# A change to a kernel

A Trainium2 kernel in Tile. Each change is traced through the code before it is run; then its result is given, and at the end why.

## The inputs

From the reference program:

~~~python
D_MODEL = 1024
BATCH = 1
SEQ = 256
DEPTH = 1
GRID_W = 64
CTX_LEN = 256
HEAD_DIM = 64
NA_HEADS = 8
NA_WIN_R = 8
NA_WIN_C = 16
GQA_HEADS = 8
GQA_KV_HEADS = 2
Q_BLOCK = 128
ROPE_THETA = 10000.0
N_EXPERTS = 32
TOP_K = 4
D_FF = D_MODEL
SWIGLU_LIMIT = 7.0
SWIGLU_ALPHA = 1.702
EXPERT_BLOCK = 128
NORM_EPS = 1e-6
NA_WIDTH = NA_HEADS * HEAD_DIM
GQA_WIDTH = GQA_HEADS * HEAD_DIM
GQA_KV_WIDTH = GQA_KV_HEADS * HEAD_DIM
IN_SPLITS = (NA_WIDTH, NA_WIDTH, GQA_KV_WIDTH, GQA_KV_WIDTH, NA_WIDTH, GQA_WIDTH, D_MODEL, D_MODEL)
KV_COLS = 2 * NA_WIDTH + 2 * GQA_KV_WIDTH
IN_COLS = sum(IN_SPLITS)
CHUNK = 64
GLA_HEADS = 4
GLA_DK = 64
GLA_DV = 128
GLA_LOWRANK = 16
GLA_TAU = 16.0
FOX_HEADS = 8
FOX_HD = 64
D_FF_2 = 2816
CONV_W = 3
EPS = 1e-6
GLA_WIDTH = GLA_HEADS * GLA_DV
FOX_WIDTH = FOX_HEADS * FOX_HD
IN_COLS_2 = sum(IN_SPLITS_2)
IN_OFFSETS = tuple(int(v) for v in np.cumsum(IN_SPLITS_2)[:-1])
_drawn_inputs = setup_inputs
def setup_inputs(seed=0):
    out = dict(first_inputs(seed))
    for name, value in second_inputs(seed + 1).items():
        if name != "x":
            out[name + "_2"] = value
    return out
def setup_inputs(seed=0):
    import zlib
    import numpy as np
    out = dict(_drawn_inputs(seed))
    spreads = {}
    factors = {'g_post_ffn': 2.977,
     'rpb': 3.609,
     'g_qnorm': 4.543,
     'g_knorm': 4.834,
     'b_router': 2.822,
     'b_gu': 6.633,
     'b_dn': 8.0,
     'norm_mix_g_2': 3.873,
     'gla_alpha_b_2': 3.783,
     'gla_out_norm_g_2': 8.0,
     'fox_q_norm_g_2': 8.0,
     'fox_k_norm_g_2': 8.0,
     'gate_b_2': 3.987,
     'norm_ffn_g_2': 12.512,
     'conv_b_2': 17.303,
     'norm_final_g_2': 7.811}
    for name, (base, spread) in spreads.items():
        noise = np.random.default_rng([zlib.crc32(name.encode()), seed]).standard_normal(out[name].shape)
        drawn = base * np.exp(spread * noise) if base else spread * noise
        out[name] = __import__('jax').numpy.asarray(drawn.astype(out[name].dtype))
    for name, factor in factors.items():
        out[name] = (out[name] * factor).astype(out[name].dtype)
    return out
~~~

## The kernel

This version passes the check below. Parts that the changes do not touch are left out, as marked.

~~~python
import math
from contextlib import ExitStack
from itertools import chain
import concourse.bass as bass
import concourse.tile as tile
from concourse import mybir
from concourse.masks import make_identity
from concourse._compat import with_exitstack
F32 = mybir.dt.float32
F32R = mybir.dt.float32r
BF16 = mybir.dt.bfloat16
I32 = mybir.dt.int32
# ... lines 13 to 20 left out
D = 1024
KD = D // P
T = 256
NT = T // P
# ... lines 25 to 62 left out
        for key in keys:
# ... lines 64 to 73 left out
        whole = math.prod(shape[1:]) * mybir.dt.size(dtype) % LINE == 0
        pool = self.large if self.at.setdefault(tag or name, whole) else self.small
        return pool.tile(shape, dtype, tag=tag or name, name=name, **more)
class Halves:
    def __init__(self, pool, dtype, tags, name):
        self.tiles = [pool.tile([P, KD // 2, T], dtype, tag=tags[n], name=f"{name}{n}") for n in range(2)]
    def __getitem__(self, at):
        p, k, t = at
        if isinstance(k, slice):
            return self.tiles[2 * k.start // KD][p, :, t]
        return self.tiles[2 * k // KD][p, k % (KD // 2), t]
def run(steps):
    for _ in steps:
        pass
def weave(main, steps, side, n):
    done = 0
    for u, _ in enumerate(main):
        while done * steps < n * (u + 1) and u < steps:
            next(side, None)
            done += 1
@with_exitstack
def kernel_body(ctx: ExitStack, tc: tile.TileContext, i: dict, out: bass.AP, dbg=None, upto=99, n_experts=NE):
    nc = tc.nc
    ctx.enter_context(tc.manual_schedule())
    def show(name, ap):
        if dbg is not None and name in dbg:
            nc.gpsimd.dma_start(out=dbg[name], in_=ap)
    const = Lined(ctx, tc, name="const", bufs=1, fill=96)
    whi = Lined(ctx, tc, name="whi", bufs=2)
    wring = Lined(ctx, tc, name="wring", bufs=RING, fill=64)
    dpool = ctx.enter_context(tc.tile_pool(name="dpool", bufs=1, space=DRAM))
    ring = Ring(nc)
    w_mod = i["w_mod"][0]
    w_in = i["w_in"][0]
    wmr = w_mod.rearrange("(p k) c -> k p c", k=KD)
    def add_mod(g, ks=range(KD)):
        for k in ks:
            ring.add(("mod", g, k), [P, 2048], wmr[k, :, g * 2048 : (g + 1) * 2048])
    def add_cols(key, w, c0, cols, first=0):
        wv = w.rearrange("(k p) c -> p k c", p=P)
        for g in range(first, cols // 256):
            ring.add((key, g), [P, KD, 256], wv[:, :, c0 + g * 256 : c0 + (g + 1) * 256])
    def add_out(key, w, g):
        ring.add((key, g), [P, 4, 512], w.rearrange("(k p) c -> p k c", p=P)[:, :, g * 512 : (g + 1) * 512])
    wm0 = w_mod.rearrange("(p k) c -> p k c", k=KD)
    for c in range(2):
        for n in range(4):
            c0 = n % 2 * D + c * 512
            ring.add(("mod", c, n, 0), [P, 4, 512], wm0[:, n // 2 * 4 : n // 2 * 4 + 4, c0 : c0 + 512])
        if c == 0:
# ... lines 124 to 130 stand in the diff
        ring.add(("ga", g), [P, KD, 256], wg[:, :, 2304 + g * 256 : 2560 + g * 256])
        add_mod(1, range(2 * g, min(2 * g + 2, 7)))
    for g in range(4):
        ring.add(("gb", g), [P, KD, 256], wg[:, :, 3328 + g * 256 : 3584 + g * 256])
        add_mod(*((1, (7,)), (2, (0, 1)), (2, (2, 3)), (2, (4,)))[g])
    for g in range(2):
        add_out("woa", i["w_out_a"][0], g)
        add_mod(2, ((5, 6), (7,))[g])
    for g in range(2):
        add_out("wob", i["w_out_b"][0], g)
    add_cols("wo", i["w_o"][0], 0, D)
    for e in range(n_experts):
        for k in range(KD):
            ring.add(("gu", e, k), [P, 2048], i["w_gu"][0, e, k * P : (k + 1) * P, :])
        for k in range(4):
            ring.add(("dn", e, k), [P, 2, D], i["w_dn"][0, e, 2 * k * P : (2 * k + 2) * P, :].rearrange("(k p) c -> p k c", p=P))
    n_moe = len(ring.plan)
    w_in2 = i["w_in_2"][0]
    for key, c0, cols in (("fq", 1552, 512), ("fk", 2064, 512), ("fv", 2576, 512), ("gv", 512, 512), ("gqk", 0, 512), ("gr", 1024, 512),
                          ("gg", 3096, 1024), ("gf", 4120, 1024)):
        add_cols(key, w_in2, c0, cols)
    for key in ("w_fox_branch_2", "w_gla_branch_2"):
        for g in range(2):
            add_out(key, i[key][0], g)
    add_cols("wo2", i["w_out_2"][0], 0, D)
    wup = i["w_up_2"][0].rearrange("(k p) c -> p k c", p=P)
    wdn = i["w_down_2"][0].rearrange("(k p) c -> p k c", p=P)
    NG = DFF2 // 256
    for g in range(NG + 1):
        for n, key in enumerate(("ua", "uv")):
            if g < NG:
                ring.add((key, g), [P, KD, 256], wup[:, :, n * DFF2 + g * 256 : n * DFF2 + (g + 1) * 256])
        if g:
            ring.add(("wd", g - 1), [P, 2, D], wdn[:, 2 * g - 2 : 2 * g, :])
    x_sb = const.tile([P, NT, D], F32, tag="x_sb", name="x_sb")
    ident = const.tile([P, P], F32, name="ident")
    mhalf = const.tile([P, 16], F32, name="mhalf")
    nc.vector.memset(mhalf, -0.5)
    w_tok = const.tile([P, NT, NE], F32, name="w_tok")
    place = const.tile([P, NT, NE], F32, tag="place", name="place")
    counts = const.tile([P, NE], I32, name="counts")
    iota_f = const.tile([P, T], F32, name="iota_f")
    pick = const.tile([32 * 3, NE], BF16, name="pick")
    colT = const.tile([P, P], F32, name="colT")
    moe = ExitStack()
    mid = Lined(moe, tc, name="mid", bufs=1)
    short = ExitStack()
    early = Lined(short, tc, name="early", bufs=1)
    wide = ExitStack()
    pw_ = Lined(wide, tc, name="wide", bufs=1, fill=32, side="right")
# ... lines 181 to 217 left out
    h_f = [pool.tile([P, KD, T], F32, tag=tag, name=f"h_f{tag}") for pool, tag in ((early, "qp"), (mid, "va"))]
    def squares(n):
        junk = early.tile([P, D], F32, tag="bias", name=f"junk{n}")
        nc.scalar.activation(out=junk, in_=(x_sb, ctx_sb)[n // 2][:, n % 2, :], func=AF.Square, accum_out=sums[:, n : n + 1])
# ... lines 222 to 275 left out
    bias_t = early.tile([P, 8, 6, 64], F32, tag="bias", name="bias_t")
# ... lines 277 to 297 left out
    def position_bias():
        bias_r = [pp.tile([P, 24, 64], F32, tag=tag, name=f"bias_r{tag}") for tag in ("qb", "kvqb")]
# ... lines 300 to 310 left out
    def expert_biases():
# ... lines 312 to 314 left out
        for r in range(3):
# ... lines 316 to 318 left out
            if r < 2:
                nc.vector.tensor_tensor(out=bf[:, 0:768], in0=bf[:, 0:768], in1=sl[:, 0:768], op=ALU.subtract)
            nc.gpsimd.dma_start(out=bgu_dr[32 * r : 32 * r + 32, :].rearrange("e (q c) -> (e q) c", q=4), in_=sl[:, 0:512])
            nc.gpsimd.dma_start(out=bdn_dr[32 * r : 32 * r + 32, :].rearrange("e (q c) -> (e q) c", q=4), in_=sl[:, 512:768])
    dense_keys = [key for key, _, _ in ring.plan if key[0] not in ("mod", "gu", "dn")]
    splits, ahead_of = {}, [0, 0]
    def split_steps(lows):
        n, end = ahead_of
        if n == end or dense_keys[n] not in ring.tiles:
            return
        key = dense_keys[n]
# ... lines 330 to 334 left out
        for q in range(4):
            wq, hq, lq = (a[:, 512 * q : 512 * q + 512] for a in flat)
            nc.scalar.copy(hq, wq)
            def low(eng=nc.vector, q=q, wq=wq, hq=hq, lq=lq):
                eng.tensor_tensor(out=lq, in0=wq, in1=hq.bitcast(F32), op=ALU.subtract)
                if q == 3:
                    ring.done(key)
            if lows is None:
                low()
            else:
                lows.append(low)
            if q == 3:
                splits[key] = (hi, lo)
                ahead_of[0] += 1
            yield q == 3
    under_way, in_use = [], []
    def split_next(steps=4, lows=None):
        for _ in range(steps):
            if ahead_of[0] >= ahead_of[1]:
                return
            if not under_way:
                if len(splits) + len(in_use) > 1:
                    return
                under_way.append(split_steps(lows))
            if next(under_way[0], True):
                under_way.clear()
    def load_split(key, steps=4):
        while key not in splits:
            split_next(1)
        hi, lo = splits.pop(key)
        in_use[:] = [key]
        split_next(steps)
        def at(k, c0, c1):
            return hi[:, k, c0:c1], lo[:, k, c0:c1]
        return at
    later = []
    def run_later():
        todo = later[:]
        later.clear()
        for f in todo:
            f()
    def mm3(ps, a, b, first, last):
        (ah, al), (bh, bl) = a, b
        nc.tensor.matmul(ps, ah, bh, start=first, stop=False)
        nc.tensor.matmul(ps, ah, bl, start=False, stop=False)
        nc.tensor.matmul(ps, al, bh, start=False, stop=last)
    def dense_T(key, cols, acts, emit, spread=False, first=0):
        for g in range(first, cols // 256):
            w = load_split((key, g), 2 if spread else 4)
            for b in range(2):
                ps = ps_a.tile([P, 512], F32, tag="a", name=f"ps_{key}_{g}_{b}")
                for n, (hi, lo) in enumerate(acts):
                    for k in range(KD):
                        mm3(ps[:, n * T : (n + 1) * T], w(k, b * P, (b + 1) * P), (hi[:, k, :], lo[:, k, :]), k == 0, k == KD - 1)
                        if spread and k == KD // 2 - 1:
                            split_next(1)
                            yield
                emit(2 * g + b, ps[:, : len(acts) * T])
                split_next(1 if spread else 2)
                yield
    def dense_tok(key, cols, acts, emit, order=None, spread=False):
        w = {}
        for g, t in order or [(g, t) for g in range(cols // 256) for t in range(NT * len(acts))]:
# ... lines 398 to 405 left out
            split_next(2)
            run_later()
            yield
    ahead_of[1] = dense_keys.index(("fq", 0))
# ... lines 410 to 429 left out
    def modulated_low(r, k, eng):
        hi, lo = (h[:, k, :] for h in h_hl[r])
        eng.tensor_tensor(out=lo, in0=h_f[r][:, k, :], in1=hi.bitcast(F32), op=ALU.subtract)
# ... lines 433 to 450 left out
    run(first_products(0))
# ... lines 452 to 466 left out
    def attention(name, q_of, kT, v_of, tiles, bias, out_of):
# ... lines 468 to 479 left out
        def likely(u, ps):
# ... lines 481 to 483 left out
            if bias is not None:
                bias(h, t, ps)
            nc.vector.tensor_reduce(out=mx[:, 0:1], in_=ps[:, :n], axis=AX.X, op=ALU.max, negate=True)
            pr = pp.tile([P, 512], F32, tag="pr", name=f"p_{name}{u}", bufs=3)
            nc.scalar.activation(out=pr[:, :n], in_=ps[:, :n], func=AF.Exp, bias=mx[:, 0:1], accum_out=mx[:, 1:2])
# ... lines 489 to 508 left out
        def values(j):
            po = ps_a.tile([P, 512], F32, tag="a", name=f"o_{name}{j}")
            for kt in range(tiles(NT - 1)):
                c0 = min(t for t in range(NT) if tiles(t) > kt) * P
                for e in range(2):
                    nc.tensor.matmul(po[64 * e : 64 * e + 64, c0:T], v_of(2 * j + e, kt), pts[2 * j + e][:, kt, c0:],
                                     start=(kt == 0), stop=(kt == tiles(NT - 1) - 1))
            del pts[2 * j], pts[2 * j + 1]
            o_hi, o_lo = out_of()
            nc.scalar.copy(o_hi[:, j, :], po[:, 0:T])
            nc.vector.tensor_tensor(out=o_lo[:, j, :], in0=po[:, 0:T], in1=o_hi[:, j, :].bitcast(F32), op=ALU.subtract)
# ... lines 520 to 536 left out
    v_a = mid.tile([P, 4, 512], F32, tag="va", name="v_a")
# ... lines 538 to 554 left out
    next(beside)
    for b in first_products(1):
        if b == 0:
            split_next()
        emit_q(b, ps_q[b][:, :T])
    for n, _ in enumerate(dense_T("qa", 512, [h_x], emit_q, first=1)):
# ... lines 561 to 563 left out
    for n, _ in enumerate(dense_T("ka", 512, [h_x, h_c], lambda cb, ps: nc.scalar.copy(kT_a[:, cb, :], ps))):
        for _ in range(2 if n else 0):
            next(beside, None)
    v_steps = dense_tok("va", 512, [h_x, h_c], lambda t, c, ps: nc.scalar.copy(v_a[:, t, c], ps))
    for _ in range(6):
        next(v_steps)
        next(beside, None)
    run(beside)
    kvqb = pp.tile([P, 2, 4, 256], F32, tag="kvqb", name="kvqb")
    kvb = kvqb[:, 0]
    qb = kvqb[:, 1].rearrange("p (t a) c -> p t (a c)", t=NT)
# ... lines 575 to 585 left out
    nc.gpsimd.tensor_tensor(out=w24l, in0=w24, in1=w24h.bitcast(F32), op=ALU.subtract)
    q_b = pp.tile([P, 4, T], F32, tag="qb", name="q_b")
# ... lines 588 to 618 left out
    def positions():
        for t in range(4):
            src = kvb[:, t, 0:P].rearrange("p (h d) -> p h d", d=HD)
# ... lines 622 to 637 left out
        for t in range(NT):
            qn = roped(qb[:, t, :].rearrange("p (h d) -> p h d", d=HD), 8, t, 0, f"q{t}",
# ... lines 640 to 649 left out
    def mod_rows():
        mrows = mid.tile([P, 4, 512], F32, tag="va", name="mrows")
# ... lines 652 to 657 left out
    def mods():
# ... lines 659 to 672 left out
        for g in (1, 2):
# ... lines 674 to 685 left out
            else:
                finish(2, row)
                ring.widen(mid, "va", 1, n_moe)
            yield
    mod_steps = mods()
    def side_a():
        yield from v_steps
        yield from dense_tok("kvb", 256, [h_x, h_c], lambda t, c, ps: nc.scalar.copy(kvb[:, t, c], ps))
        turns = positions()
        for _ in dense_tok("qb", 512, [h_x], lambda t, c, ps: nc.scalar.copy(qb[:, t, c], ps)):
            next(turns)
            yield
        for n, _ in enumerate(dense_T("ga", D, [h_x], gate(tga))):
            next(turns, None)
            if n < 7:
                next(mod_steps)
            yield
        run(turns)
# ... lines 704 to 709 left out
    run(side)
# ... lines 711 to 716 left out
    def merge(key, o, gate, then, spread=False):
        for g in range(2):
            w = load_split((key, g), 2 if spread else 4)
            for c2 in range(2):
                for b in range(2):
# ... lines 722 to 729 left out
                    split_next(1)
                    yield
    def both(ga, gb, yh, yl):
        def then(c):
            nc.vector.tensor_tensor(out=gb[:, c, :], in0=gb[:, c, :], in1=ga[:, c, :], op=ALU.add)
            nc.scalar.copy(yh[:, c, :], gb[:, c, :])
            nc.gpsimd.tensor_tensor(out=yl[:, c, :], in0=gb[:, c, :], in1=yh[:, c, :].bitcast(F32), op=ALU.subtract)
        return then
    def side_b():
        next(mod_steps)
# ... lines 740 to 742 left out
        for gen in (dense_T("gb", D, [h_x], gate(tgb), spread=True), merge("woa", o_of(0), tga, None, spread=True)):
            for n, _ in enumerate(gen):
                if n % 2:
                    next(mod_steps, None)
# ... lines 747 to 750 left out
    weave(attention("b", lambda h, t: q_b[half(h), h // 2, t * P : (t + 1) * P], lambda h: kT_b[half(h), h // 4, :],
                    lambda h, kt: kvb[:, kt, P + (h // 4) * HD : P + (h // 4 + 1) * HD], lambda t: 4, None, lambda: o_of(1)), 18, side, 25)
    run(side)
# ... lines 754 to 760 left out
    run(merge("wob", o_of(1), tgb, both(tga, tgb, *y_hl)))
    att.close()
    more = Lined(moe, tc, name="more", bufs=MORE)
    ring.widen(more, "ring", MORE, n_moe)
    ring.pump()
    emoe = ExitStack()
    mp0 = Lined(emoe, tc, name="moe0", bufs=1)
    pw = [mp0.tile([P, NT, 3 * CAP], F32, name=f"pw{n}") for n in range(2)]
    nc.gpsimd.memset(pw[1], 0.0)
    btab = mp0.tile([96, 3 * D], BF16, name="btab")
    nc.gpsimd.dma_start(out=btab[:, 0 : 2 * D], in_=bgu_dr)
    nc.gpsimd.dma_start(out=btab[:, 2 * D :], in_=bdn_dr)
    def select(e, blk, name):
        slots = iota_f[:, blk * CAP : (blk + 1) * CAP]
        one = mp0.tile([P, NT, CAP], BF16, tag="one" + name[0], name=f"one{name}", bufs=2 if name[0] == "e" else 1)
        for t in range(NT):
            nc.vector.tensor_scalar(out=one[:, t, :], in0=slots, scalar1=place[:, t, e : e + 1], scalar2=None, op0=ALU.is_equal)
        return one
    mix = ExitStack()
    pp = Lined(mix, tc, name="mix", bufs=1)
    h2 = const.tile([P, NT, D], F32, tag="hy", name="h2")
    h2T = pp.tile([P, KD, T], F32, name="h2T")
    ysum = pp.tile([P, NT, 4], F32, name="ysum")
    yr = pp.tile([P, NT, 4], F32, name="yr")
    halves = [slice(0, 512), slice(512, 1024)]
    fold = pp.tile([P, NE], F32, name="fold")
    nc.vector.tensor_reduce(out=fold, in_=ident.rearrange("p (q e) -> p e q", e=NE), axis=AX.X, op=ALU.add)
    parts = mp0.tile([P, NT, 3, D], BF16, name="parts")
    def residual(t):
        nc.vector.tensor_reduce(out=yr[:, t, 0:1], in_=ysum[:, t], axis=AX.X, op=ALU.add)
        rstd_of(yr[:, t, 0:1], yr[:, t, 0:1], 1, 1.0 / D, 4.0 * EPS)
        yield
        for n, c in enumerate(halves):
            nc.vector.scalar_tensor_tensor(out=x_sb[:, t, c], in0=h2[:, t, c], scalar=yr[:, t, 0:1], in1=x_sb[:, t, c], op0=ALU.mult, op1=ALU.add)
            jk = pp.tile([P, 512], F32, tag="jk", name=f"jx{t}{n}", bufs=2)
            nc.scalar.activation(out=jk, in_=x_sb[:, t, c], func=AF.Square, accum_out=yr[:, t, 1 + n : 2 + n])
        yield
        nc.vector.tensor_tensor(out=h2[:, t, :], in0=x_sb[:, t, :], in1=tables[2], op=ALU.mult)
        nc.vector.tensor_tensor(out=yr[:, t, 1:2], in0=yr[:, t, 1:2], in1=yr[:, t, 2:3], op=ALU.add)
        rstd_of(yr[:, t, 1:2], yr[:, t, 1:2], 1, 1.0 / D)
        yield
        for c in halves:
            nc.vector.scalar_tensor_tensor(out=h2[:, t, c], in0=h2[:, t, c], scalar=yr[:, t, 1:2], in1=tables[1][:, c], op0=ALU.mult, op1=ALU.add)
            yield
        pts = []
        for a in range(2):
            pts.append(ps_t.tile([P, 4, P], F32, tag="t", name=f"ph{t}{a}"))
            for b in range(4):
                nc.tensor.transpose(pts[a][:, b, :], h2[:, t, (4 * a + b) * P : (4 * a + b + 1) * P], ident)
        yield
        for a in range(2):
            nc.scalar.copy(h2T[:, 4 * a : 4 * a + 4, t * P : (t + 1) * P], pts[a])
        yield
    def in_parts(t):
# ... lines 815 to 825 stand in the diff
        nc.vector.tensor_tensor(out=h2[:, t, c], in0=ps, in1=tables[0][:, c], op=ALU.mult)
        jk = pp.tile([P, 512], F32, tag="jk", name=f"jk{g}{t}", bufs=2)
        nc.scalar.activation(out=jk[:, :256], in_=ps, func=AF.Square, accum_out=ysum[:, t, g : g + 1])
    rows = [residual(t) for t in range(NT)]
    last_two = [(2, 0), (3, 0), (2, 1), (3, 1)]
    for n, _ in enumerate(dense_tok("wo", D, [tuple(y_hl)], emit_y, [(0, 0), (0, 1), (1, 0), (1, 1)] + last_two)):
        if n == 5:
            next(rows[0])
            next(rows[0])
        elif n == 6:
            next(rows[0])
    wide.close()
    for tag in ("whi", "wlo"):
        ring.widen(whi, tag, 2, n_moe - 4)
    more2 = Lined(moe, tc, name="more2", bufs=MORE2, fill=32, side="right")
    ring.widen(more2, "ring", MORE2, n_moe)
    ring.pump()
    top = pp.tile([P, NT, 8], F32, name="top")
    idx = pp.tile([P, NT, 8], U32, name="idx")
    wt = pp.tile([P, NT, 4], F32, name="wt")
    rs = pp.tile([P, NT, 4], F32, name="rs")
    one4 = pp.tile([P, NT, 4, NE], F32, name="one4")
    lg = pp.tile([P, NT, NE], F32, name="lg")
    mask_b = pp.tile([P, NT, NE], BF16, name="mask_b")
    def route(t):
        ps = ps_a.tile([P, 512], F32, tag="a", name=f"ps_r{t}")
        for k in range(KD):
            q = k % 4
            nc.tensor.matmul(ps[32 * q : 32 * q + 32, :P], w_r[:, k, :], h2T[:, k, t * P : (t + 1) * P], start=(k < 4), stop=(k >= 4))
        lgT = pp.tile([P, P], F32, name=f"lgT{t}")
        nc.scalar.copy(lgT, ps[:, :P])
        yield
        ps = ps_a.tile([P, 512], F32, tag="a", name=f"ps_lg{t}")
# ... lines 859 to 866 stand in the diff
        with nc.allow_low_precision("zeros and ones are exact in bfloat16"):
            nc.vector.tensor_reduce(out=mask_b[:, t, :], in_=one4[:, t].rearrange("p j e -> p e j"), axis=AX.X, op=ALU.add)
        yield
# ... lines 870 to 876 stand in the diff
    ps_p = ps_a.tile([P, NT + 1, NE], F32, tag="a", name="ps_p")
    nc.tensor.matmul(ps_p[:, 0, :], tri_b, mask_b[:, 0, :], start=True, stop=True)
    nc.tensor.matmul(ps_p[:, 1, :], ones_b, mask_b[:, 0, :], start=True, stop=False)
    nc.tensor.matmul(ps_p[:, 1, :], tri_b, mask_b[:, 1, :], start=False, stop=True)
    nc.tensor.matmul(ps_p[:, 2, :], ones_b, mask_b[:, 0, :], start=True, stop=False)
# ... lines 882 to 891 stand in the diff
        nc.vector.tensor_tensor(out=one4[:, t], in0=one4[:, t], in1=wt[:, t, :].rearrange("p (j o) -> p j o", o=1).to_broadcast([P, 4, NE]), op=ALU.mult)
    nc.vector.tensor_reduce(out=w_tok, in_=one4.rearrange("p t j e -> p t e j"), axis=AX.X, op=ALU.add)
    if dbg is not None:
        show("x1", x_sb)
        show("w_tok", w_tok)
        show("place", place)
    mix.close()
    psp.close()
    if upto < 4:
        return
    mp = Lined(emoe, tc, name="moe", bufs=1)
    ps_u = emoe.enter_context(tc.tile_pool(name="ps_u", bufs=1, space=PSUM))
    ps_y = emoe.enter_context(tc.tile_pool(name="ps_y", bufs=1, space=PSUM))
# ... lines 905 to 911 stand in the diff
        for t in range(NT):
            for q in range(3):
                for k in range(KD):
                    nc.tensor.matmul(px[:, k, :], parts[:, t, q, k * P : (k + 1) * P], one[:, t, :],
                                     start=(t == 0 and q == 0 and k == 0), stop=(t == NT - 1 and q == 2 and k == KD - 1))
        xe = mp.tile([P, KD, CAP], F32, tag="xe" + name[0], name=f"xe{name}")
        nc.scalar.copy(xe, px)
        return xe
    def slot_weights(w, e, blk, groups):
        slots = iota_f[:, blk * CAP : (blk + 1) * CAP]
        for t in range(NT):
            for c in groups:
                nc.vector.tensor_scalar(out=w[:, t, c * CAP : (c + 1) * CAP], in0=slots, scalar1=place[:, t, e : e + 1],
                                        scalar2=w_tok[:, t, e : e + 1], op0=ALU.is_equal, op1=ALU.mult)
    def turn_weights(w, name):
        pt = ps_x.tile([P, 2, T], F32, tag="x", name=f"pw{name}")
        for c in range(2):
            for t in range(NT):
                nc.tensor.transpose(pt[:, c, t * P : (t + 1) * P], w[:, t, c * CAP : c * CAP + P], ident)
        sw = mp.tile([P, 2, T], F32, tag="sw" + name[0], name=f"sw{name}", bufs=1)
        nc.vector.tensor_copy(sw, pt)
        return sw
    def up(e, xe, name, release=False):
        pg = ps_u.tile([P, 512], F32, tag="g", name=f"pg{name}")
        pl = ps_u.tile([P, 512], F32, tag="l", name=f"pl{name}")
        sel = pick[:, e : e + 1].to_broadcast([96, CAP])
        for ch in range(4):
            nc.tensor.matmul((pg, pl)[ch // 2][64 * (ch % 2) : 64 * (ch % 2) + 64, :], sel, btab[:, ch * 512 : (ch + 1) * 512],
                             start=True, stop=False)
        def products(k, chunks):
            w = ring.get(("gu", e, k))
            for ch in chunks:
                nc.tensor.matmul((pg, pl)[ch // 2][64 * (ch % 2) : 64 * (ch % 2) + 64, :], xe[:, k, :], w[:, ch * 512 : (ch + 1) * 512],
                                 start=False, stop=(k == KD - 1))
            if release and 3 in chunks:
                ring.done(("gu", e, k))
        for k in range(KD // 2):
            products(k, range(4))
        for chunks in ((0, 1), (2, 3)):
            for k in range(KD // 2, KD):
                products(k, chunks)
        g = mp.tile([P, 512], F32, tag="g", name=f"g{name}", bufs=1)
        s = mp.tile([P, 512], F32, tag="s", name=f"s{name}", bufs=1)
        a = mp.tile([P, 512], F32, tag="act", name=f"a{name}")
        nc.vector.tensor_scalar_min(g, pg, 7.0)
        nc.scalar.activation(out=s, in_=g, func=AF.Sigmoid, scale=1.702)
        nc.vector.tensor_tensor(out=g, in0=g, in1=s, op=ALU.mult)
        for c in (slice(0, 256), slice(256, 512)):
            nc.vector.tensor_scalar(out=a[:, c], in0=pl[:, c], scalar1=7.0, scalar2=-7.0, op0=ALU.min, op1=ALU.max)
            nc.vector.scalar_tensor_tensor(out=a[:, c], in0=a[:, c], scalar=1.0, in1=g[:, c], op0=ALU.add, op1=ALU.mult)
# ... lines 962 to 968 left out
            nc.scalar.copy(aT[:, 2 * c : 2 * c + 2], pt[:, 2 * c : 2 * c + 2])
        return aT
    def down(e, aT, at, release=False):
        sel = pick[:, e : e + 1].to_broadcast([96, CAP])
        for c in range(2):
            nc.tensor.matmul(at[c], sel, btab[:, 2048 + c * 512 : 2048 + (c + 1) * 512], start=True, stop=False)
        for k in range(KD):
            w = ring.get(("dn", e, k // 2))
            for c in range(2):
                nc.tensor.matmul(at[c], aT[:, k % 4, 64 * (k // 4) : 64 * (k // 4) + 64],
                                 w[:, k % 2, c * 512 : (c + 1) * 512], start=False, stop=(k == KD - 1))
            if release and k % 2:
                ring.done(("dn", e, k // 2))
    def scatter_steps(sw, yb, name):
        for t in range(NT):
            for c in range(2):
                po = ps_o.tile([P, 512], F32, tag="o", name=f"po{name}{t}{c}")
                nc.tensor.matmul(po, sw[:, c, t * P : (t + 1) * P], yb[c], start=True, stop=True)
                sl = y[:, t, c * 512 : (c + 1) * 512]
                nc.vector.tensor_tensor(out=sl, in0=po, in1=sl, op=ALU.add)
                yield
    def scatter(*args):
        run(scatter_steps(*args))
    def overflow(e):
        def block(b):
            name = f"v{e}_{b}"
            xe = gather(e, b, name)
            slot_weights(pw[1], e, b, (0, 2))
            a = up(e, xe, name)
            sw = turn_weights(pw[1], name)
            aT = turn_act(a, name)
            py = ps_o.tile([P, 512], F32, tag="o", name=f"py{name}")
            down(e, aT, [py[64 * c : 64 * c + 64, :] for c in range(2)])
            yb = mp.tile([P, 512], F32, tag="ybv", name=f"yb{name}")
            nc.scalar.copy(yb, py)
            scatter(sw, [yb, yb], name)
        n = nc.values_load(counts[0:1, e : e + 1], min_val=0, max_val=T)
        with tc.If(n > CAP):
            block(1)
            with tc.If(n > 2 * CAP):
                block(2)
                block(3)
    NX = n_experts
    xs_ = {}
    gains = const.tile([P, 2, D], F32, tag="tab", name="gains")
    def row_to_all(dst, row):
        nc.gpsimd.dma_start(out=dst, in_=row.to_broadcast([P, D]))
    def last_tables():
        row_to_all(gains[:, 0, :], mod_dr[3:4, :])
        row_to_all(gains[:, 1, :], i["norm_mix_g_2"])
# ... lines 1019 to 1031 stand in the diff
        act = up(e, xs_.pop(e), f"e{e}", release=True)
        pre_gather(e + 1, one)
        if last_one:
            run(spread)
            sw = turn_weights(pw[0], f"e{e}")
        elif not odd and e:
            sw = turn_weights(pw[0], f"e{e}")
            spread = scatter_steps(sw, yb, f"e{e}")
        act_T = turn_act(act, f"e{e}")
        if not odd and e:
            slot_weights(pw[0], e, 0, (0, 2))
        if last_one:
            last_tables()
            ring.pump()
        if not odd:
            py = [ps_y.tile([P, 512], F32, tag=f"y{c}", name=f"py{e}_{c}") for c in range(2)]
        rows = [slice(64 * (odd ^ c), 64 * (odd ^ c) + 64) for c in range(2)]
# ... lines 1049 to 1061 stand in the diff
        for n, c in enumerate(halves):
            nc.scalar.activation(out=junk[n], in_=y[:, t, c], func=AF.Square, accum_out=ysq[:, t, n : n + 1])
    def y_gained(t, eng):
        eng.tensor_tensor(out=y[:, t, :], in0=y[:, t, :], in1=gains[:, 0, :], op=ALU.mult)
    def y_rstd(t):
        nc.vector.tensor_tensor(out=ysq[:, t, 2:3], in0=ysq[:, t, 0:1], in1=ysq[:, t, 1:2], op=ALU.add)
        rstd_of(ysq[:, t, 3:4], ysq[:, t, 2:3], 1, 1.0 / D)
    def y_added(t):
        for c in halves:
            nc.vector.scalar_tensor_tensor(out=x_sb[:, t, c], in0=y[:, t, c], scalar=ysq[:, t, 3:4], in1=x_sb[:, t, c], op0=ALU.mult, op1=ALU.add)
    lows = []
    stm = const.tile([P, NT, 6], F32, tag="place", name="stm")
    junk = lambda name: [ps_u.tile([P, 512], F32, tag="gl"[n], name=f"{name}{n}") for n in range(2)]
    def x_squares(t, st, junk):
        for n, c in enumerate(halves):
            nc.scalar.activation(out=junk[n], in_=x_sb[:, t, c], func=AF.Square, accum_out=st[:, t, n : n + 1])
    def norm_rstd(t, st, parts):
        nc.vector.tensor_reduce(out=st[:, t, 4:5], in_=st[:, t, 0:parts], axis=AX.X, op=ALU.add)
        rstd_of(st[:, t, 5:6], st[:, t, 4:5], 1, 1.0 / D)
    def lows_next(*engines):
        for eng in engines:
            lows.pop(0)(eng)
# ... lines 1084 to 1105 stand in the diff
    moe.close()
    if upto < 5:
        return
    post = ExitStack()
    pp = Lined(post, tc, name="post", bufs=1, fill=96)
    psp = ExitStack()
    ps_a = psp.enter_context(tc.tile_pool(name="ps_a2", bufs=3, space=PSUM))
    ps_t = psp.enter_context(tc.tile_pool(name="ps_t2", bufs=2, space=PSUM))
    ps_s = psp.enter_context(tc.tile_pool(name="ps_s2", bufs=3, space=PSUM))
    ring.pump()
    def norm_T(gains, hi, lo, name, st):
        def of(t):
            xs = [pp.tile([P, 512], F32, tag="pr", name=f"n{name}{t}{a}", bufs=3) for a in range(2)]
            for a, c in enumerate(halves):
                nc.vector.scalar_tensor_tensor(out=xs[a], in0=x_sb[:, t, c], scalar=st[:, t, 5:6], in1=gains[:, c], op0=ALU.mult, op1=ALU.mult)
            yield
            pts = []
            for a in range(2):
                pt = (ps_t, ps_s)[t].tile([P, 4, P], F32, tag="ts"[t], name=f"pn{name}{t}{a}")
                for b in range(4):
                    nc.tensor.transpose(pt[:, b, :], xs[a][:, b * P : (b + 1) * P], ident)
                h, l = (v[:, 4 * a : 4 * a + 4, t * P : (t + 1) * P] for v in (hi, lo))
                nc.scalar.copy(h, pt)
                pts.append((pt, h, l))
            yield
            for pt, h, l in pts:
                nc.vector.tensor_tensor(out=l, in0=pt, in1=h.bitcast(F32), op=ALU.subtract)
            yield
        steps = [of(t) for t in range(NT)]
        return lambda t: next(steps[t])
    hh = Halves(pp, F32R, ("hh0", "hh1"), "hh")
    hl = Halves(pp, F32R, ("hl0", "hl1"), "hl")
# ... lines 1138 to 1152 stand in the diff
        for g in range(2):
            nc.sync.dma_start(out=fg[64 * g : 64 * g + 64, n : n + 1], in_=i[name].rearrange("o d -> d o"))
    q_f = pp.tile([P, 4, T], F32, tag="A", name="q_f")
    muls, turns = [], []
    def flush(todo):
        for f in todo[:]:
            f()
            todo.remove(f)
    def emit_fox(which, dst):
        def emit(t, c, ps):
            flush(turns)
            flush(muls)
            j0 = c.start // P
            src = pp.tile([P, 256], F32, tag="fx", name=f"fx{which}{t}{j0}", bufs=3)
            sq = pp.tile([P, 256], F32, tag="sq", name=f"sq{which}{t}{j0}", bufs=2)
            nc.scalar.copy(src, ps)
            sv = src.rearrange("p (h d) -> p h d", d=HD)
            r = head_rstd(sv, 4, f"f{which}{t}{j0}", sq)
            def scaled():
                nc.gpsimd.tensor_tensor(out=sv, in0=sv, in1=r.rearrange("p (h o) -> p h o", o=1).to_broadcast([P, 4, HD]), op=ALU.mult)
                turns.append(turned)
            def turned():
                pt = ps_t.tile([P, 4, P], F32, tag="t", name=f"pfx{which}{t}{j0}")
                for j in range(2):
                    nc.tensor.transpose(pt[:, j, :], src[:, j * P : (j + 1) * P], ident)
                nc.scalar.mul(dst[:, j0 : j0 + 2, t * P : (t + 1) * P], pt[:, 0:2, :], fg[:, which : which + 1])
            muls.append(scaled)
        return emit
    k_f = pp.tile([P, 4, T], F32, tag="kf", name="k_f")
    v_f = pp.tile([P, NT, 512], F32, name="v_f")
    gv_ = pp.tile([P, NT, 512], F32, name="gv_")
    gr = pp.tile([P, NT, 512], F32, name="gr")
    gT = pp.tile([P, 4, T], F32, name="gT")
    nar = pp.tile([P, T], F32, name="nar")
    la = pp.tile([P, NT, 264], F32, name="la")
    lf = la[:, :, 256:264]
    cq = pp.tile([P, NT, 8], F32, name="cq")
    fb0 = const.tile([P, 8, P], F32, tag="tab2", name="fb0")
    fb1 = const.tile([P, 8, 2, P], F32, tag="tab", name="fb1")
    def decays():
        pn = ps_s.tile([P, 512], F32, tag="s", name="pn")
        for k in range(KD):
            mm3(pn[0:32, 0:T], (w24h[:, k, :], w24l[:, k, :]), (hh[:, k, :], hl[:, k, :]), k == 0, k == KD - 1)
        nc.scalar.copy(nar[0:32, :], pn[0:32, 0:T])
        yield
        pz = ps_s.tile([P, NT, 256], F32, tag="s", name="pz")
        for t in range(NT):
            nc.tensor.matmul(pz[:, t, :], nar[:, t * P : (t + 1) * P], w2, start=True, stop=True)
        pf = ps_s.tile([P, NT, P], F32, tag="s", name="pf")
        for t in range(NT):
# ... lines 1203 to 1209 left out
        nc.scalar.activation(out=e, in_=e, func=AF.Exp, scale=-1.0)
        nc.scalar.activation(out=e, in_=e, func=AF.Ln, bias=1.0)
        nc.vector.scalar_tensor_tensor(out=la, in0=z, scalar=0.0, in1=e, op0=ALU.min, op1=ALU.subtract)
# ... lines 1213 to 1230 left out
        nc.vector.tensor_tensor(out=fb0, in0=mask, in1=fb1[:, :, 0, :], op=ALU.subtract)
        nc.scalar.mul(fb1[:, :, 0, :], fb1[:, :, 0, :], -1.0)
        yield
        nc.vector.tensor_tensor(out=fb1[:, :, 1, :], in0=mask, in1=fb1[:, :, 1, :], op=ALU.subtract)
# ... lines 1235 to 1240 left out
    first = dense_tok("fq", 512, [h_x], emit_fox(0, q_f), [(0, 0), (1, 0), (0, 1), (1, 1)])
    ahead_of[1] = dense_keys.index(("fk", 0))
    norm(1)
    next(first)
    next(first)
# ... lines 1246 to 1248 left out
    next(first)
    ahead_of[1] = len(dense_keys)
# ... lines 1251 to 1275 left out
    for n, _ in enumerate(first):
        if n == 0:
            next(dec_steps)
    for n, _ in enumerate(dense_tok("fk", 512, [h_x], emit_fox(1, k_f))):
        if n in (0, 2):
            next(dec_steps)
    for n, _ in enumerate(dense_tok("fv", 512, [h_x], lambda t, c, ps: nc.scalar.copy(v_f[:, t, c], ps))):
        flush(turns if n else muls)
        next(dec_steps, None)
    for _ in dense_tok("gv", 512, [h_x], lambda t, c, ps: nc.scalar.copy(gv_[:, t, c], ps)):
        next(dec_steps, None)
    run(dec_steps)
    tgg = const.tile([P, KD, T], F32, tag="hy", name="tgg")
    tgf = pp.tile([P, KD, T], F32, tag="B", name="tgf")
    def gates(dst, n):
        return lambda cb, ps: nc.scalar.activation(out=dst[:, cb, :], in_=ps, func=AF.Tanh, scale=0.5, bias=gbh[:, 8 * n + cb : 8 * n + cb + 1])
# ... lines 1292 to 1304 left out
    run(side)
    sg_hi = pp.tile([P, 4, T], F32R, tag="sgh", name="sg_hi")
    sg_lo = pp.tile([P, 4, T], F32R, tag="sgl", name="sg_lo")
    def linear_attention():
# ... lines 1309 to 1315 left out
        last = pp.tile([P, 2, 4], F32, name="last")
        dec = pp.tile([P, 2, 4], F32, name="dec")
        IT = 1.0 / 16.0
        nc.scalar.mul(last, pb_.rearrange("p j (c l) -> p j c l", l=64)[:, :, :, 63], IT)
        for j in range(2):
            for c in range(4):
                nc.scalar.activation(out=ebl[:, j, 64 * c : 64 * c + 64], in_=pb_[:, j, 64 * c : 64 * c + 64], func=AF.Exp,
                                     scale=-IT, bias=last[:, j, c : c + 1])
        nc.scalar.activation(out=dec, in_=last, func=AF.Exp)
        nc.scalar.activation(out=ebp, in_=pb_, func=AF.Exp, scale=IT)
        nc.scalar.activation(out=ebn, in_=pb_, func=AF.Exp, scale=-IT)
# ... lines 1327 to 1392 left out
        for t, (o, _) in enumerate(outs):
# ... lines 1394 to 1398 left out
            nc.vector.tensor_tensor(out=sg_lo[:, :, sl], in0=pt, in1=sg_hi[:, :, sl].bitcast(F32), op=ALU.subtract)
# ... lines 1400 to 1404 left out
    for n, _ in zip(SIDE_G, linear_attention()):
        for _ in range(n):
            next(side)
    run(side)
# ... lines 1409 to 1413 left out
    run(merge("w_gla_branch_2", (sg_hi, sg_lo), tgg, both(tgf, tgg, y_hi, y_lo)))
# ... lines 1415 to 1417 left out
    def emit_x(t, c, ps):
# ... lines 1419 to 1421 left out
        nc.scalar.activation(out=jk, in_=x_sb[:, t, c], func=AF.Square, accum_out=xsq[:, t, g : g + 1])
# ... lines 1423 to 1425 left out
    ahead_of[1] = dense_keys.index(("ua", 0))
    for n, _ in enumerate(dense_tok("wo2", D, [(y_hi, y_lo)], emit_x, [(0, 0), (0, 1), (1, 0), (1, 1)] + last_two)):
        if n == 6:
            norm(0)
            ahead_of[1] = len(dense_keys)
            split_next(2)
            ahead_of[1] = ahead_of[0]
    ahead_of[1] = len(dense_keys)
# ... lines 1434 to 1464 left out
    for g in range(NG + 1):
        if g < NG:
# ... lines 1467 to 1469 left out
            for b, ps in up2("ua", g) if g else enumerate(firsts):
                j = 2 * g + b
                nc.scalar.activation(out=cv[:, b, :], in_=ps, func=AF.Identity, scale=convw[:, 2, j : j + 1], bias=colT[:, 24 + j : 25 + j])
# ... lines 1473 to 1476 left out
            for b, ps in up2("uv", g):
                nc.vector.tensor_tensor(out=cv[:, b, :], in0=cv[:, b, :], in1=ps, op=ALU.mult)
                nc.scalar.copy(ah[:, b, :], cv[:, b, :])
                nc.vector.tensor_tensor(out=al[:, b, :], in0=cv[:, b, :], in1=ah[:, b, :].bitcast(F32), op=ALU.subtract)
# ... lines 1481 to 1485 left out
    def last_sums(t):
        for c, cs in enumerate(halves):
            nc.vector.tensor_tensor(out=x_sb[:, t, cs], in0=acc[t][c], in1=x_sb[:, t, cs], op=ALU.add)
            jk = pp.tile([P, 512], F32, tag="pr", name=f"jo{t}{c}", bufs=3)
            nc.scalar.activation(out=jk, in_=x_sb[:, t, cs], func=AF.Square, accum_out=fs[:, t, c : c + 1])
# ... lines 1491 to 1507 left out
    next(out0)
    last_rstd(1)
    run(out0)
    run(last_out(1))
# ... lines 1512 to 1554 left out
~~~

## The check

Each version is built for the chip and then run in the instruction-level simulator with its race detector on. The run must end, and the outputs must be finite and agree with the reference within bounds. A version can fail by a data race, a semaphore race, a deadlock, NaN or inf, wrong values, a read of memory that it has not written, or a refusal by the build. The simulator fills memory that was never written with NaN and refuses most reads of bytes that still belong to an earlier tile. Tile gives a tile its slot at its first write; tiles of one tag take their slots in the order in which the code first writes them, while other ready work may be reordered; a deadlock over slots is found when the kernel is built.

## Change 1, to the kernel above

~~~diff
--- before.py
+++ after.py
@@ -124,7 +124,7 @@
             wv = w_in.rearrange("(k p) c -> p k c", p=P)
             ring.add(("qa", 0), [P, KD, 256], wv[:, :, 1280:1536])
     add_cols("qa", w_in, 1280, 512, 1)
-    for key, c0, cols in ( ("ka", 0, 512), ("va", 512, 512), ("kvb", 1024, 256), ("qb", 1792, 512)):
+    for key, c0, cols in (("ka", 0, 512), ("va", 512, 512), ("kvb", 1024, 256), ("qb", 1792, 512)):
         add_cols(key, w_in, c0, cols)
     wg = w_in.rearrange("(k p) c -> p k c", p=P)
     for g in range(4):
@@ -815,11 +815,10 @@
         r = h2[:, t, :]
         nc.scalar.copy(parts[:, t, 0, :], r)
         yield
-        nc.vector.tensor_tensor(out=r, in0=r, in1=parts[:, t, 0, :], op=ALU.subtract)
+        (nc.gpsimd, nc.vector)[t].tensor_tensor(out=r, in0=r, in1=parts[:, t, 0, :], op=ALU.subtract)
         yield
         nc.scalar.copy(parts[:, t, 1, :], r)
-        yield
-        nc.vector.tensor_tensor(out=parts[:, t, 2, :], in0=r, in1=parts[:, t, 1, :], op=ALU.subtract)
+        nc.gpsimd.tensor_tensor(out=parts[:, t, 2, :], in0=r, in1=parts[:, t, 1, :], op=ALU.subtract)
         yield
     def emit_y(t, c, ps):
         g = c.start // 256
@@ -859,8 +858,6 @@
         nc.tensor.matmul(ps[:, :NE], lgT, fold, start=True, stop=True)
         nc.vector.tensor_tensor(out=lg[:, t, :], in0=ps[:, :NE], in1=b_r, op=ALU.add)
         nc.vector.max(out=top[:, t, :], in_=lg[:, t, :])
-        nc.vector.tensor_scalar_mul(rs[:, t, 0:1], top[:, t, 0:1], -1.0)
-        nc.scalar.activation(out=wt[:, t, :], in_=top[:, t, 0:4], func=AF.Exp, bias=rs[:, t, 0:1], accum_out=rs[:, t, 1:2])
         nc.vector.max_index(out=idx[:, t, :], in_max=top[:, t, :], in_values=lg[:, t, :])
         nc.vector.tensor_tensor(out=one4[:, t], in0=iota_f[:, 0:NE].rearrange("p (o e) -> p o e", o=1).to_broadcast([P, 4, NE]),
                                 in1=idx[:, t, 0:4].rearrange("p (j o) -> p j o", o=1).to_broadcast([P, 4, NE]), op=ALU.is_equal)
@@ -870,7 +867,7 @@
     routes = [route(t) for t in range(NT)]
     splits3 = [in_parts(t) for t in range(NT)]
     (x0, x1), (r0, r1), (p0, p1) = rows, routes, splits3
-    for step in (x0, x1, x0, x0, x1, x0, x1, r0, p0, x1, x1, r0, p1, x1, x1, p0, r1, p0, p1, p1, r1):
+    for step in (x0, x1, x0, x0, x1, x0, x1, r0, p0, p0, x1, x1, r0, p1, x1, x1, p1, p0, r1, p1, r1):
         next(step)
     ring.widen(const, "tab", 1, n_moe - 12)
     ring.pump()
@@ -882,10 +879,11 @@
     nc.tensor.matmul(ps_p[:, 2, :], ones_b, mask_b[:, 1, :], start=False, stop=True)
     nc.vector.scalar_tensor_tensor(out=place, in0=ps_p[:, 0:NT, :], scalar=1.0, in1=mask_b, op0=ALU.add, op1=ALU.mult)
     nc.vector.tensor_scalar_add(place, place, -1.0)
+    first = select(0, 0, "e0")
     nc.vector.tensor_copy(counts, ps_p[:, 2, :])
-    first = select(0, 0, "e0")
-    run(p0)
-    run(p1)
+    nc.vector.tensor_scalar_mul(rs[:, :, 0:1], top[:, :, 0:1], -1.0)
+    for t in range(NT):
+        nc.scalar.activation(out=wt[:, t, :], in_=top[:, t, 0:4], func=AF.Exp, bias=rs[:, t, 0:1], accum_out=rs[:, t, 1:2])
     nc.vector.reciprocal(rs[:, :, 2:3], rs[:, :, 1:2])
     for t in range(NT):
         nc.vector.tensor_scalar_mul(wt[:, t, :], wt[:, t, :], rs[:, t, 2:3])
@@ -905,7 +903,7 @@
     ps_x = emoe.enter_context(tc.tile_pool(name="ps_x", bufs=2, space=PSUM))
     ps_o = emoe.enter_context(tc.tile_pool(name="ps_o", bufs=2, space=PSUM))
     y = const.tile([P, NT, D], F32, tag="hy", name="y")
-    nc.vector.memset(y, 0.0)
+    nc.gpsimd.memset(y, 0.0)
     def gather(e, blk, name, one=None):
         one = select(e, blk, name) if one is None else one
         px = ps_x.tile([P, KD, CAP], F32, tag="x", name=f"px{name}")
@@ -1019,13 +1017,12 @@
     def pre_gather(e, one=None):
         if e < NX:
             xs_[e] = gather(e, 0, f"e{e}", one)
+    pre_gather(0, first)
     yb, sw = None, None
     spread = iter(())
     for e in range(NX):
         odd, last_one = e % 2, e == NX - 1
         overflow(e)
-        if e == 0:
-            pre_gather(0, first)
         one = None if last_one else select(e + 1, 0, f"e{e + 1}")
         if odd or not e:
             slot_weights(pw[0], e, 0, (1,) if odd else (0, 2))
@@ -1049,13 +1046,15 @@
         down(e, act_T, [py[c][rows[c], :] for c in range(2)], release=True)
         next(spread, None)
         next(spread, None)
+        if last_one:
+            ahead_of[1] = len(dense_keys)
+            in_use.clear()
+            split_next()
         if odd:
             yb = [mp.tile([P, 512], F32, tag=f"yb{c}", name=f"yb{e}_{c}") for c in range(2)]
             for c in range(2):
                 (nc.scalar.copy, nc.vector.tensor_copy)[c](yb[c], py[c])
     spread = scatter_steps(sw, yb, f"e{e}")
-    ahead_of[1] = len(dense_keys)
-    in_use.clear()
     last = spread
     ysq = const.tile([P, NT, 4], F32, name="ysq")
     def y_squares(t, junk):
@@ -1084,22 +1083,17 @@
     next(last)
     next(last)
     y_squares(0, junk("jy0"))
-    split_next(4, lows)
+    split_next(3, lows)
     y_rstd(0)
-    q0, q1 = lows[:2]
-    del lows[:2]
-    lows_next(nc.gpsimd, nc.gpsimd)
     y_gained(0, nc.vector)
     y_added(0)
-    split_next(1, lows)
     x_squares(0, stm, junk("jx0"))
     next(last)
+    next(last)
+    y_squares(1, junk("jy1"))
+    split_next(1, lows)
     norm_rstd(0, stm, 2)
-    next(last)
-    split_next(1, lows)
-    y_squares(1, junk("jy1"))
-    y_gained(1, nc.gpsimd)
-    split_next(2, lows)
+    lows_next(nc.vector)
     if dbg is not None:
         show("x2", x_sb)
     emoe.close()
@@ -1138,15 +1132,14 @@
     norm = norm_T(gains[:, 1, :], hh, hl, "m", stm)
     norm(0)
     y_rstd(1)
-    q0()
-    q1()
     norm(0)
+    y_gained(1, nc.vector)
     norm(0)
-    lows_next(nc.gpsimd, nc.gpsimd)
     y_added(1)
     x_squares(1, stm, [pp.tile([P, 512], F32, tag="pr", name=f"jx1{n}", bufs=3) for n in range(2)])
     lows_next(nc.vector, nc.vector)
     norm_rstd(1, stm, 2)
+    lows_next(nc.vector)
     h_x = (hh, hl)
     fg = pp.tile([P, 2], F32, name="fg")
     for n, name in enumerate(("fox_q_norm_g_2", "fox_k_norm_g_2")):
~~~

### Trace

1. Hunks in diff order.
 - `add_cols` loop: whitespace only.
 - `in_parts`: the first subtraction goes to GpSimd for t=0, the third part goes to GpSimd, and one yield is dropped. Touches `h2` (tag "hy") and `parts`.
 - `route`: the `rs` negate and the Exp into `wt` are removed.
 - Step list: p0 and p1 now appear three times each.
 - After `place`: `first = select(...)` moves up, `run(p0)` and `run(p1)` go, and negate and Exp are added for both t.
 - `y` memset moves to GpSimd (tag "hy").
 - `pre_gather(0, first)` moves ahead of the expert loop.
 - Last expert: `ahead_of`, `in_use.clear()` and `split_next()` move in, touching "fq" splits in the `whi` pool.
 - Tail: `split_next(3, lows)` and `split_next(1, lows)`; `q0`/`q1` go; y_squares(1) and y_gained(1) are re-placed.

2. Are the generators driven to their ends, given no `run(p0)`?
 - New `in_parts` has yields after the copy, after the subtract, and after copy plus subtract: three.
 - p0 stands at positions 9, 10 and 18; p1 at 14, 17 and 20. Both issue all their instructions.
 - `residual` yields 7 times. `rows[0]` got three nexts in the `wo` loop and gets x0 at 1, 3, 4, 6, which makes 7. x1 stands at 2, 5, 7, 11, 12, 15, 16, also 7.
 - r0 is at 8 and 13, r1 at 19 and 21; two yields each. No StopIteration arises and no tail is lost.

3. `in_parts` overwrites `r = h2[:, t, :]`. Does that come before the transposes that need the old value?
 - t=0: the transposes are x0's sixth yield (position 4) and the copy into `h2T` its seventh (position 6). p0 starts at 9 and subtracts at 10.
 - t=1: by position 12, x1 has had five nexts, so both halves of `scalar_tensor_tensor` on `h2` are written. p1's copy at 14 reads the finished row.
 - The transposes come at 15 and `h2T` at 16. p1's in-place subtract is at 17, after both.
 - r1 first reads `h2T` for t=1 at 19. The order holds in code, and Tile adds the cross-engine waits for PE reads against the GpSimd or VectorE write.

4. Are the GpSimd operands legal? `h2` and `parts` are both SBUF tiles, fp32 and bf16, with matching [P, 1024] shapes. Of the memory spaces, the Trainium skill bars GpSimd only from PSUM, and none is named here. The arithmetic is the same subtract with the same output dtype. `parts[:, t, 1, :]` is written by ScalarE right before the third subtraction reads it; that is a tracked dependency.

5. Softmax move. Does anything read `wt` or `rs` before the new lines write them?
 - `route` after the change uses `lg`, `top`, `idx`, `one4`, `mask_b` only.
 - New: `rs[:, :, 0:1]` is the negated `top[:, :, 0:1]`, both [P, 2, 1]. For t=0 and 1, Exp then writes `wt[:, t, :]` and `rs[:, t, 1:2]`.
 - After that comes `nc.vector.reciprocal(rs[:, :, 2:3], rs[:, :, 1:2])`, then the scaling of `wt` and of `one4`. All bytes are written before the first read, and `mix.close()` is later still. The values equal those of the old placement.
 - `first` reads `place` after `tensor_scalar_add(place, place, -1.0)`. `counts` is now copied afterwards from `ps_p`, still before `psp.close()`.

6. `y` on GpSimd shares tag "hy" with `h2`, so the memset as first write waits for `h2`'s release. The last accessors are transposes, ScalarE copies into `parts`, and GpSimd and VectorE subtractions, all issued earlier in code. None of them waits on `y`, so there is no cycle. The scatter's `in1=sl` read on VectorE then waits for the memset.

7. `pre_gather(0, first)` before `overflow(0)`: can an overflow block clobber it?
 - Names: `xe` for e0 uses tag "xee", overflow names start with v and use "xev". `one` tags are "onee" and "onev". `first` is read by gather(0) before select(1).
 - "onee" has two buffers. ps_x "x" has two; `px` e0 is freed by `nc.scalar.copy(xe, px)`, issued before the If.
 - A middle trip, e=5, already has gather(5) issued in trip 4 before overflow(5), so trip 0 now has that same shape.
 - `parts` is complete by step 2, and `pre_gather` and `xs_` are defined above the call.

8. `split_next()` at e=31: which weights, which slots, and can ScalarE stall forever?
 - `down(..., release=True)` has called done on every gu and dn of expert 31. `ring.widen(whi, tag, 2, n_moe - 4)` carries a bound of n_moe-4, and the last four plan entries before n_moe are the dn tiles. Ring bodies are left out.
 - The hq copies on ScalarE follow in code the `aT` copies that PE needs. PE can therefore finish up and down without them, and slots and the load of fq 0 can come free. The yb copies after them only wait in queue.
 - Is ("fq", 0) in `ring.tiles` then? From this spot to the old `split_next(4, lows)` no printed line calls the ring. The old code popped two saved lows and then two more, which needs four appended there, so the key was present in the same ring state.

9. Count splits and lows.
 - At e=31: four steps with `lows=None`; each low runs on VectorE at once, q=3 calls `ring.done` and sets `splits[fq0]`, `ahead_of[0]` goes up by one, `under_way` clears.
 - `split_next(3, lows)`: `len(splits) + len(in_use)` is 1, so fq 1 starts; lows has 3. `split_next(1, lows)`: lows has 4.
 - Pops: one before `emoe.close()`, two after `x_squares(1, ...)`, one after `norm_rstd(1, ...)`: four. The queue empties exactly, and all `lo` of fq 1 is written before `next(first)`.
 - Two keys occupy two slots of `whi` (bufs=2). fq 1 needs to be in `ring.tiles`; as before, done(fq 0) precedes it.

10. The y/x tail.
 - The scatter yields four times: two nexts, then two nexts. `y_squares(0)` comes after t=0's two adds and `y_squares(1)` after t=1's two.
 - ps_u junk order is jy0, jx0, jy1, with one buffer each, all written by ScalarE.
 - t=1: squares, `y_rstd(1)`, `y_gained(1, nc.vector)`, `y_added(1)`, `x_squares(1)`, `norm_rstd(1)`. The gain comes after the squares, which need ungained `y`, and before the add.
 - `gains` (tag "tab") and `y` (tag "hy") are const tiles, so `emoe.close()` does not free them; `fb1` and `tgg` take those tags later.
 - `norm_rstd(0)` precedes `norm(0)`, which gets its three nexts. "pr" has 3 buffers: norm(0) takes two; jx10 takes the third; jx11 reuses a slot whose transposes were issued at the second `norm(0)`.

11. Weighing: no suspicion stayed open on printed lines. The riskiest new access is the split of fq 0 into the `whi`/`wlo` slots inside trip 31. The all-released state after `down(..., release=True)` and the matching low count of four close it. Second is the in-place GpSimd subtract on `h2`, closed by the step order in step 3. What remains is ring and split code not printed. The forecast is a pass.

Verdict before the run: it passes the check (chance of passing: 91 in 100).

### Result

The version passed the check.

## Why change 1 passed

A near version read memory that it had not written, or went out of bounds:

~~~text
RuntimeError: Attempt to read data for sbuf tensor parts_2978 (id: 282) accessed memory that's potentially conflicting with
  - o_0_1308 (line 76, id: 124)
~~~

From that version to this one:

~~~diff
--- before.py
+++ after.py
@@ -125,5 +125,5 @@
             ring.add(("qa", 0), [P, KD, 256], wv[:, :, 1280:1536])
     add_cols("qa", w_in, 1280, 512, 1)
-    for key, c0, cols in ( ("ka", 0, 512), ("va", 512, 512), ("kvb", 1024, 256), ("qb", 1792, 512)):
+    for key, c0, cols in (("ka", 0, 512), ("va", 512, 512), ("kvb", 1024, 256), ("qb", 1792, 512)):
         add_cols(key, w_in, c0, cols)
     wg = w_in.rearrange("(k p) c -> p k c", p=P)
@@ -816,9 +816,8 @@
         nc.scalar.copy(parts[:, t, 0, :], r)
         yield
-        nc.vector.tensor_tensor(out=r, in0=r, in1=parts[:, t, 0, :], op=ALU.subtract)
+        (nc.gpsimd, nc.vector)[t].tensor_tensor(out=r, in0=r, in1=parts[:, t, 0, :], op=ALU.subtract)
         yield
         nc.scalar.copy(parts[:, t, 1, :], r)
-        yield
-        nc.vector.tensor_tensor(out=parts[:, t, 2, :], in0=r, in1=parts[:, t, 1, :], op=ALU.subtract)
+        nc.gpsimd.tensor_tensor(out=parts[:, t, 2, :], in0=r, in1=parts[:, t, 1, :], op=ALU.subtract)
         yield
     def emit_y(t, c, ps):
~~~

The easiest break was the generator count. Change 1 deletes `run(p0)` and `run(p1)`, the only lines that would drain whatever the step tuple left over. The tuple advances each of `p0` and `p1` exactly three times, at positions 9, 10, 18 and 14, 17, 20.

The near version lacks those drains too, but its `in_parts` has four yields: copy, subtract, copy, subtract. Three `next` calls stop at the yield after `nc.scalar.copy(parts[:, t, 1, :], r)`, so `parts[:, t, 2, :]` is never written for either t.

`gather` loops `for q in range(3)`, so its matmul with `parts[:, t, 2, ...]` is likely the read in the message. The message itself names only tensor `parts_2978` and the conflicting tile `o_0_1308`; the bytes still belong to that earlier tile.

In this version the yield between the second copy and the last subtract is gone. The third `next` issues both, and `nc.gpsimd.tensor_tensor(out=parts[:, t, 2, :], ...)` writes the third part. That, not the move to GpSimd, closes the fault.

The rule comes from the code (a generator issues only up to the yield it is advanced to) and from the check's rule against reading another tile's bytes. The near version on a chip: not run.

The trace in hindsight. The forecast was right. Step 2 decided it: three yields against three advances, with `run(p0)` gone. Recounted, the residual steps are 3 plus 4 for `x0` and 7 for `x1`, and the routes two each; they agree. Step 4 is false in "the third subtraction reads": `in_parts` has two subtractions per t, and the second one reads `parts[:, t, 1, :]` and writes the third part. Step 5's "only" is too narrow: `route` also uses `h2T` and `lgT`, though neither `wt` nor `rs`. Step 8 is false in saying that `down(..., release=True)` called done on every gu: `down` calls `ring.done` on the dn tiles alone, and the gu tiles were released earlier by `up(..., release=True)`; all are released by that point all the same. Step 8 also rested on left-out ring and split lines. The pass settles that the split calls supplied the four lows popped later, that the build found no slot deadlock, and that the early `pre_gather(0, first)` was accepted. It settles nothing about the chip.

To carry over. When a change removes the calls that drain a generator, count its yields against the remaining `next` calls, and check that every slice a later loop reads is written before the last yield reached.
